# A change to a kernel

A Trainium2 kernel in raw Bass. Each change is traced through the code before it is run; then its result is given, and at the end why.

## The inputs

From the reference program:

~~~python
D_MODEL = 1024
BATCH = 1
SEQ = 1024
DEPTH = 1
DEC_BATCH = 8
DEC_SEQ = 4
PAST_LEN = 4096
PAGE_SIZE = 128
N_HEADS = 8
HEAD_DIM = 64
ATT_WIDTH = N_HEADS * HEAD_DIM
Q_BLOCK = 128
CONV_CH = D_MODEL // 2
CONV_WIDTH = 31
PEER_HEADS = 8
N_KEYS = 128
N_EXPERTS = N_KEYS * N_KEYS
PEER_KEY_DIM = 256
HALF_KEY = PEER_KEY_DIM // 2
TOPK = 16
PEER_BLOCK = 128
PLE_DIM = 256
RMS_EPS = 1e-6
LN_EPS = 1e-5
IN_SPLITS = (ATT_WIDTH, 2 * ATT_WIDTH, 3 * ATT_WIDTH, 3 * ATT_WIDTH + N_HEADS,
             3 * ATT_WIDTH + N_HEADS + CONV_CH, 3 * ATT_WIDTH + N_HEADS + 2 * CONV_CH,
             3 * ATT_WIDTH + N_HEADS + 2 * CONV_CH + D_MODEL)
IN_COLS = 3 * ATT_WIDTH + N_HEADS + 2 * CONV_CH + 2 * D_MODEL
kernel_name = 'fox_conformer_peer_hybrid_step'
F32 = jnp.float32
~~~

The reference program's inputs, by name, type and shape:

~~~text
x_prompt: float32 [1, 1024, 1024]
x_sample: float32 [8, 4, 1024]
cache_k: float32 [1, 320, 128, 8, 64]
cache_v: float32 [1, 320, 128, 8, 64]
cache_lf: float32 [1, 320, 128, 8]
state_conv: float32 [1, 8, 30, 512]
page_table: int32 [8, 32]
p_prompt: float32 [1, 1, 1024, 256]
p_sample: float32 [1, 8, 4, 256]
g_mix: float32 [1, 1024]
w_in: float32 [1, 1024, 4616]
b_f: float32 [1, 8]
w_dw: float32 [1, 31, 512]
b_dw: float32 [1, 512]
ln_g: float32 [1, 512]
ln_b: float32 [1, 512]
w_conv_proj: float32 [1, 512, 1024]
w_att_proj: float32 [1, 512, 1024]
w_out: float32 [1, 1024, 1024]
g_ffn: float32 [1, 1024]
w_pq: float32 [1, 1024, 2048]
sub_keys: float32 [1, 2, 128, 128]
exp_u: float32 [1, 16384, 1024]
exp_v: float32 [1, 16384, 1024]
g_ple: float32 [1, 1024]
w_ple: float32 [1, 256, 1024]
w_ple_gate: float32 [1, 1024, 1024]
g_final: float32 [1024]
~~~

## The kernel

This version passes the check below. Parts that the changes do not touch are left out, as marked.

~~~python
import numpy as np
import concourse.bass as bass
from concourse import mybir
from contextlib import ExitStack
F32 = mybir.dt.float32
F32R = mybir.dt.float32r
I32 = mybir.dt.int32
U32 = mybir.dt.uint32
ACT = mybir.ActivationFunctionType
ALU = mybir.AluOpType
AX = mybir.AxisListType
ds = bass.ds
P = 128
D = 1024
KD = D // P
SEQ = 1024
NT = SEQ // P
BD, SD = 8, 4
NS = BD * SD
T = SEQ + NS
# ... lines 21 to 24 left out
AC = AW // P
HPC = P // DH
CC = 512
CK = CC // P
# ... lines 29 to 31 left out
NPAGES = 32
PH, NK, TOPK = 8, 128, 16
SLOTS = PH * TOPK
PLE = 256
# ... lines 36 to 44 left out
WS = 4
GRP = 4
# ... lines 47 to 49 left out
V_MIX, V_PLE, V_BDW, V_LNG, V_LNB = 0, 8, 16, 20, 24
# ... lines 51 to 57 left out
def hold(eng, sem, value, passed):
    eng.wait_ge(sem, value)
    eng.sem_inc(passed, 1)
class Steps:
    def __init__(self, eng, sem):
        self.eng, self.sem, self.n = eng, sem, 0
# ... lines 64 to 86 left out
    def sb(self, name, shape, dt=F32):
        t = self.ctx.enter_context(self.nc.sbuf_tensor(f"{self.stage}_{name}", shape, dt))
        self.end = self.nc.sbuf_base
        return t
    def placed(self, name, shape, dt=F32):
        t = self.sb(name, shape, dt)
        return t, self.end - 4 * int(np.prod(shape[1:]))
    def over(self, name, shape, dt, at):
        return self.nc.alloc_sbuf_tensor_at(f"{self.stage}_{name}", shape, dt, offset=at)
    def ps(self, name, shape=(P, 512)):
        return self.ctx.enter_context(self.nc.psum_tensor(f"{self.stage}_ps_{name}", list(shape), F32))
    def sem(self, name):
        self.sems.append(self.ctx.enter_context(self.nc.semaphore(f"{self.stage}_{name}")))
        return self.sems[-1]
    def block(self):
        return self.ctx.enter_context(self.nc.Block())
# ... lines 103 to 114 left out
        block = s.block()
# ... lines 116 to 138 left out
        def _(pool):
            pool.memset(sh.ident[:, :], 0.0).then_inc(e["zeroed"], 1)
            pool.wait_ge(e["zeroed"], 1)
            pool.affine_select(out=sh.ident[:, :], in_=sh.ident[:, :], compare_op=ALU.not_equal, fill=1.0,
                               base=0, pattern=[[-1, P]], channel_multiplier=1).then_inc(e["const"], 1)
            pool.memset(sh.ones[:, :], 1.0).then_inc(e["const"], 1)
            pool.memset(sh.zeros[:, :], 0.0).then_inc(e["const"], 1)
# ... lines 146 to 199 left out
                dve.tensor_scalar(ssq[0:n, t:t + 1], ssq[0:n, t:t + 1], 1.0 / D, RMS_EPS, ALU.mult, ALU.add).then_inc(e["shifted"], 1)
# ... lines 201 to 210 left out
def w_view(w):
    return w[0].rearrange("(k p) n -> p k n", p=P)
def project_inputs(nc, sh, io, uT, u_at, qkvT, z, gp, gs, ring_at, split_at, spare_at):
# ... lines 214 to 217 left out
    NQ, N = 3 * AC, len(start)
    HB = BD // 2
    with Scope(nc, "inproj") as s:
        ring = s.over("w", [P, WS, KD, P], F32, ring_at)
# ... lines 222 to 232 left out
        loaded = [s.sem(f"w_loaded{j}") for j in range(WS)]
# ... lines 234 to 236 left out
        block = s.block()
# ... lines 238 to 361 left out
        self.io = io
        self.ring = s.over("pages", [P, 4, QUAD, AW], F32, PAGES_AT)
# ... lines 364 to 407 left out
        block = s.block()
# ... lines 409 to 485 left out
        def _(act):
            act.activation(qkvT[:, 0:AC, :], qkvT[:, 0:AC, :], ACT.Copy, scale=SCALE).then_inc(e["q_scaled"], 1)
            act.wait_ge(e["z_ready"], 1)
            act.activation(a[:, :], a[:, :], ACT.Exp).then_inc(e["exp_ready"], 1)
            act.wait_ge(e["exp_ready"], 1)
            act.activation(a[:, :], a[:, :], ACT.Ln, bias=1.0).then_inc(e["exp_ready"], 1)
            for t in range(NT + 1):
                n = P if t < NT else NS
                act.wait_ge(e["k_turned"], t + 1)
                act.activation(ktok[0:n, t, :], kb[t % 2][0:n, :], ACT.Copy).then_inc(e["k_copied"], 1)
# ... lines 496 to 566 left out
    uses = []
# ... lines 568 to 600 left out
        pT = s.sb("probsT", [P, 2, NT, P])
# ... lines 602 to 605 left out
        ring = pages.ring
# ... lines 607 to 615 left out
        sb_, tb, ob = s.ps("s", (P, SEQ)), s.ps("t"), s.ps("o")
# ... lines 617 to 622 left out
        loaded = [s.sem(f"qk_loaded{b}") for b in range(2)]
# ... lines 624 to 627 left out
        block = s.block()
# ... lines 629 to 632 left out
        def split(q):
            g, x = q // STEPS, q % STEPS % KSTEPS
            return g, x // GRP, x % GRP
# ... lines 636 to 710 left out
            def turn_keys(q, pair):
                r = stage_of(q)
                if pair == 0:
                    pe.wait_ge(page_in[r], 16 * QUAD * (q // 4 + 1))
                for c in (2 * pair, 2 * pair + 1):
                    take_x(c % 2, ("key", AC * q + c))
                    for p in range(QUAD):
                        last = pe.transpose(xt[c % 2][:, p * P:(p + 1) * P], ring[:, r, p, c * P:(c + 1) * P], sh.ident[:, :])
                    last.then_inc(x_turned[c % 2], 1)
# ... lines 720 to 787 left out
            def turn(n, half):
                qb = n % NT
                u = (("low", "high")[half], n)
                if u not in use_at:
                    return
                pe.wait_ge(e["exp_ready"], n + 1)
                take_t(u)
                for kb in range(4 * half, min(4 * half + 4, qb + 1)):
                    last = pe.transpose(tb[:, (kb - 4 * half) * P:(kb - 4 * half + 1) * P], sc[:, n % 2, kb * P:(kb + 1) * P], sh.ident[:, :])
                last.then_inc(e["t_turned"], 1)
# ... lines 798 to 1051 left out
NA = 3
TA = NA * P
TB = T - TA
CB = TB // 2
def first_tokens(nc, sh, io, attT, yT, u2A):
    wi, wo = w_view(io["w_in"]), w_view(io["w_out"])
    proj = (w_view(io["w_att_proj"]), w_view(io["w_conv_proj"]))
    NG2 = 2 * KD
    with Scope(nc, "first") as s:
# ... lines 1061 to 1072 left out
        ob = [[s.ps(f"o{b}{f}") for f in range(2)] for b in range(2)]
# ... lines 1074 to 1076 left out
        g_loaded, p_loaded = ([s.sem(f"{x}_loaded{j}") for j in range(4)] for x in ("gate", "proj"))
# ... lines 1078 to 1081 left out
        block = s.block()
        xp = io["x_prompt"][0].rearrange("(t p) d -> t p d", p=P)
        @block.sync
        def _(sp):
# ... lines 1086 to 1117 left out
        def _(pool):
            for y in range(NG2):
                pool.wait_ge(g_loaded[y % 4], 16 * (y // 4) + 16)
                if y >= 2:
                    pool.wait_ge(e["gate_ready"], y - 1)
                pool.tensor_copy(high[:, y % 2, :, :], gw[:, y % 4, :, :]).then_inc(e["w_high"], 1)
                pool.wait_ge(e["w_high"], y + 1)
                pool.tensor_tensor(low[:, y % 2, :, :], gw[:, y % 4, :, :], high[:, y % 2, :, :], ALU.subtract).then_inc(e["w_split"], 1)
        @block.tensor
        def _(pe):
            def gate(y):
# ... lines 1129 to 1169 left out
            def turn(t):
                pe.wait_ge(e["normed"], t + 1)
                if t >= 2:
                    pe.wait_ge(e["low_copied"], t - 1)
                    pe.wait_ge(e["high_copied"], t - 1)
                for k in range(KD):
                    last = pe.transpose(pb[2 * (t % 2) + k // 4][:, (k % 4) * P:(k % 4 + 1) * P], u[:, t, k * P:(k + 1) * P], sh.ident[:, :])
                last.then_inc(e["turned"], 1)
# ... lines 1178 to 1191 left out
        def _(act):
# ... lines 1193 to 1229 left out
        def _(dve):
# ... lines 1231 to 1282 left out
            for t in range(NA):
# ... lines 1284 to 1291 left out
                dve.tensor_scalar(ssq[:, t:t + 1], ssq[:, t:t + 1], 1.0 / D, RMS_EPS, ALU.mult, ALU.add).then_inc(e["shifted"], 1)
                if t >= 1:
                    evict(t - 1)
                dve.wait_ge(e["rooted"], t + 1)
                dve.reciprocal(rr[:, t:t + 1], ssq[:, t:t + 1]).then_inc(e["inverted"], 1)
                dve.wait_ge(e["inverted"], t + 1)
                dve.scalar_tensor_tensor(out=u[:, t, :], in0=h[:, t, :], scalar=rr[:, t:t + 1], in1=gain[:, :],
# ... lines 1299 to 1400 stand in the diff
    NC_ = 70
# ... lines 1402 to 1411 left out
    def tiles_in(t):
        return 16 * (t + 1) if t < NT else 16 * NT + 16 * REP
    def v_begin(t):
        return (P * t + LAG) // TOPK
# ... lines 1416 to 1430 stand in the diff
            return V, v % NV, v_in[v % NV], v // NV, v - NV
        at, lap = (v - VX) % (NU + NV), (v - VX) // (NU + NV)
        if at < NV:
            return V, at, v_in[at], VX // NV + lap, (v - NV if lap == 0 else v - NU - NV)
# ... lines 1435 to 1448 stand in the diff
        return OUT + y * 4 // 3
    def turn_slot(l):
# ... lines 1451 to 1468 stand in the diff
                place(("proj", x), slot)
        for y in range(2 * NLATE):
            if out_slot(y) == slot:
                place(("out", y), slot)
        for l in range(NLATE):
            if turn_slot(l) == slot:
                place(("turn", 2 * l), slot)
                place(("turn", 2 * l + 1), slot)
    PK = PLE // P
# ... lines 1478 to 1485 stand in the diff
        sbase = s.sb("sbase", [P, TOPK])
# ... lines 1487 to 1495 left out
        xst = s.sb("x_rows", [P, D])
        ssq, rr = s.sb("ssq", [P, 2, NT + 1]), s.sb("r", [P, 2, NT + 1])
# ... lines 1498 to 1507 stand in the diff
        wg = s.over("w_gate", [P, KD, D], F32, at)
        wp = s.over("w_ple", [P, PK, D], F32, at + 4 * KD * D)
        h2 = s.over("h", [P, 2, D], F32, at + 4 * (KD + PK) * D)
        at = mix_at
        woB, wkB = s.over("late_w_out", [P, KD, D], F32, at), s.over("late_keys", [P, 2, KD, 4 * P], F32, at)
# ... lines 1513 to 1519 stand in the diff
        wb = [s.ps(f"w{i}") for i in range(3)]
        names = ("piece_ready sc_read x_loaded xb_made tv_ready gate_done idx_ready idx_turned idxT_ready "
# ... lines 1522 to 1535 stand in the diff
        late_stored = [s.sem(f"late_rows_stored{b}") for b in range(2)]
        u_in, v_in = sh.u_loaded, sh.v_loaded
        block = s.block()
        spread4 = spread[:, :, :].rearrange("p g (m c) -> p g m c", c=NS)
        QS = NS // 4
        def late_cols(c, start=0):
            return slice(start + c * CB, start + (c + 1) * CB)
        def late_rows(l):
            return rows[NA + l], slice(l * P, l * P + rows[NA + l])
        def made(eng, *piece):
# ... lines 1546 to 1551 stand in the diff
            return [(x[g * NS:g * NS + QS], g) for g in range(4)]
        @block.sync
        def _(sp):
# ... lines 1555 to 1584 left out
            def load_weights():
                made(sp, "job", NJOB - 1)
                for l in (NLATE - 2, NLATE - 1):
                    sp.wait_ge(*stored_rows(l))
# ... lines 1589 to 1606 stand in the diff
                sp.wait_ge(e["y_made"], t + 1)
                if t < NT:
                    sp.dma_start(io["y_prompt"][0, t * P:(t + 1) * P, :], yout[:, :]).then_inc(y_stored, 16)
                else:
# ... lines 1611 to 1622 stand in the diff
            def load_late_x(l):
                t = NA + l
                if l >= 2:
                    sp.wait_ge(e["late_normed"], l - 1)
# ... lines 1627 to 1645 left out
            def load_late_keys(q):
                if q < 2:
# ... lines 1648 to 1669 stand in the diff
                for i in range(2, KD):
# ... lines 1671 to 1679 left out
                        load_late_keys(q)
# ... lines 1681 to 1688 stand in the diff
        @block.gpsimd
        def _(pool):
            pool.iota(iota[:, :], [[1, NC_]], base=0, channel_multiplier=0, allow_small_or_imprecise_dtypes=True)\
                .then_inc(e["iota_made"], 1)
            def gather_u(n, k):
# ... lines 1694 to 1698 left out
                h = n - PH * tile_of(n)
# ... lines 1700 to 1709 stand in the diff
                if before is None:
# ... lines 1711 to 1718 left out
            for n in range(NTICK):
# ... lines 1720 to 1722 left out
                for k in range(TOPK):
                    if n < NUNIT:
                        gather_u(n, k)
# ... lines 1726 to 1731 stand in the diff
                if use_of[piece]:
                    pe.wait_ge(bank_free[bank_of[piece]], use_of[piece])
                return bank[bank_of[piece]]
            def score(j):
# ... lines 1736 to 1743 stand in the diff
                    evicted(pe, "turn", 2 * l)
                    evicted(pe, "turn", 2 * l + 1)
                    x, w, tok = u2B, wkB, late_rows(l)[1]
                out = take("job", j)
# ... lines 1748 to 1753 stand in the diff
                    pe.wait_ge(e["late_u_loaded"], 32)
# ... lines 1755 to 1775 left out
            def late_turn(y):
# ... lines 1777 to 1782 left out
                last.then_inc(e["piece_ready"], 1)
            def front(slot):
# ... lines 1785 to 1790 stand in the diff
# ... lines 1791 to 1815 left out
            def weigh(v):
                t, m = min(v // P, NT), (v - P * min(v // P, NT)) // 4
                final = m == (NS if t < NT else QS) - 1
                for g in range(4):
                    ring, at, sem, lap, before = v_slot(v + g)
# ... lines 1821 to 1826 left out
                for f in range(2):
                    for g in range(4):
                        ring, at, sem, lap, before = v_slot(v + g)
# ... lines 1830 to 1838 left out
                pe.wait_ge(e["p_loaded"], tiles_in(t))
# ... lines 1840 to 1850 left out
            def gate(t, f):
# ... lines 1852 to 1861 left out
# ... lines 1862 to 1869 stand in the diff
# ... lines 1870 to 1887 left out
        def _(act):
            def take_job(j):
# ... lines 1890 to 1894 left out
                act.activation(scst[0:n, j % 2, :], bank[b][0:n, :], ACT.Copy).then_inc(bank_free[b], 1)
# ... lines 1896 to 1901 stand in the diff
                    evicted(act, "proj", x - 2)
                b = bank_of[("gate", x)]
                act.activation(sgB[:, x % 2, :], bank[b][:, 0:CB], ACT.Sigmoid).then_inc(bank_free[b], 1)
# ... lines 1905 to 1908 left out
            def late_take(y):
# ... lines 1910 to 1912 left out
                b = bank_of[("turn", y)]
# ... lines 1914 to 1921 stand in the diff
# ... lines 1922 to 1946 left out
            def spread_weights(t):
# ... lines 1948 to 1952 left out
                act.activation(spread[:, :, 0:(each - 1) * (NS + 1) + 1:NS + 1],
                               tb[:, P:P + 4 * each].rearrange("p (g m) -> p g m", g=4), ACT.Copy).then_inc(e["spread_made"], 1)
# ... lines 1955 to 1961 stand in the diff
            def scale_gate():
                act.wait_ge(e["weights_loaded"], 48)
                for k in range(KD):
                    act.activation(wg[:, k, :], wg[:, k, :], ACT.Copy, scale=sh.vec[:, V_PLE + k:V_PLE + k + 1])\
                        .then_inc(e["wg_scaled"], 1)
            def root(t):
                act.wait_ge(e["shifted"], t + 1)
# ... lines 1969 to 1974 stand in the diff
                if t >= 1:
                    act.wait_ge(e["ple_ready"], 2 * t)
                for f in range(2):
                    last = act.activation(u3T[:, 4 * f:4 * f + 4, :], wb[f][:, :].rearrange("p (k n) -> p k n", n=P), ACT.Copy)
                last.then_inc(e["u3T_made"], 1)
                act.activation(pT[:, :, :], wb[2][:, 0:PK * P].rearrange("p (k n) -> p k n", n=P), ACT.Copy).then_inc(e["pT_made"], 1)
# ... lines 1981 to 1985 left out
# ... lines 1986 to 1994 stand in the diff
# ... lines 1995 to 2001 left out
                for t in range(NT + 1):
                    if n == v_begin(t):
# ... lines 2004 to 2013 stand in the diff
# ... lines 2014 to 2026 left out
        def _(dve):
            st = Steps(dve, e["chain"])
            dve.wait_ge(e["iota_made"], 1)
            def pick(n):
# ... lines 2031 to 2047 left out
                at, spans = 0, []
# ... lines 2049 to 2091 left out
            def late_weigh(x):
                i, c, r = x // 4, x // 2 % 2, x % 2
                evicted(dve, "gate", x)
# ... lines 2095 to 2107 stand in the diff
                for f in range(2):
# ... lines 2109 to 2117 left out
                dve.tensor_scalar(late_ssq[0:n, l:l + 1], late_ssq[0:n, l:l + 1], 1.0 / D, RMS_EPS, ALU.mult, ALU.add)                    .then_inc(e["late_shifted"], 1)
# ... lines 2119 to 2130 left out
            def front(slot):
                for x in range(NHALF):
                    if mix_slot(x) + 2 == slot:
                        late_weigh(x)
                for l in range(NLATE):
                    if out_slot(2 * l + 1) + 2 == slot:
                        late_sum(l)
                    if out_slot(2 * l + 1) + 4 == slot:
                        late_norm(l)
# ... lines 2140 to 2149 left out
            def take_indices(t):
# ... lines 2151 to 2154 left out
                dve.tensor_copy(idxT[:, t % 2, 0:w], tb[:, 0:w]).then_inc(e["idxT_ready"], 1)
            def add_sums(t):
                h = h2[:, t % 2, :]
                dve.wait_ge(e["y_copied"], t + 1)
# ... lines 2159 to 2169 stand in the diff
            def invert(t):
                dve.wait_ge(e["rooted"], t + 1)
                dve.reciprocal(rr[:, 0, t:t + 1], ssq[:, 0, t:t + 1]).then_inc(e["inverted"], 1)
# ... lines 2173 to 2186 left out
            def finish(t):
# ... lines 2188 to 2190 left out
                if t >= 1:
# ... lines 2192 to 2197 stand in the diff
                if n + LEAD < NUNIT:
# ... lines 2199 to 2217 left out
def program(nc, io):
    with Scope(nc, "all") as s:
        sh = Shared()
        sh.ident, sh.ones, sh.zeros = s.sb("ident", [P, P]), s.sb("ones", [P, P]), s.sb("zeros", [P, 512])
        sh.vec, sh.wdw, sh.bf = s.sb("vec", [P, NVEC]), s.sb("wdw", [P, CWID * CK]), s.sb("bf", [H, 1])
        sh.q_s = nc.dram_tensor("q_rows", (H, DH + 2, SEQ), F32, kind="Internal").ap()
        sh.k_s = nc.dram_tensor("k_rows", (H, DH + 2, SEQ), F32, kind="Internal").ap()
        sh.cum_s = nc.dram_tensor("cum_rows", (2, NG, H, GRP * SD), F32, kind="Internal").ap()
        sh.ex_s = nc.dram_tensor("decay_rows", (NG, P, H, PAGE), F32, kind="Internal").ap()
        sh.u_f = nc.dram_tensor("normed_features", (P, KD, T), F32, kind="Internal").ap()
        sh.h_s = nc.dram_tensor("residual_rows", (NT + 1, P, D), F32, kind="Internal").ap()
# ... lines 2229 to 2235 stand in the diff
        sh.v_loaded = [s.sem(f"v_loaded{i}") for i in range(8)]
        with Scope(nc, "mix") as m:
            attT, att_at = m.placed("attT", [P, AC, T])
            yT, y_at = m.placed("yT", [P, CK, T])
            with Scope(nc, "heads") as hd:
# ... lines 2241 to 2252 left out
                attention(nc, sh, io, qkvS, vtok, attT, taps, pages)
# ... lines 2254 to 2261 stand in the diff
_OUTS = [("y_prompt", (1, SEQ, D)), ("y_sample", (BD, SD, D)), ("k_prompt", (1, 1, SEQ, H, DH)),
# ... lines 2263 to 2281 left out
~~~

## The check

Each version is built for the chip and then run in the instruction-level simulator with its race detector on. The run must end, and the outputs must be finite and agree with the reference within bounds. A version can fail by a data race, a semaphore race, a deadlock, NaN or inf, wrong values, a read of memory that it has not written, or a refusal by the build. The simulator fills memory that was never written with NaN and refuses most reads of bytes that still belong to an earlier tile. The race detector takes semaphore waits and drains, with what follows from them, as order. Queue order serves between TensorE's matmuls and transposes, except in the row-tile case below; on another engine it does not order a compute instruction's write after an earlier compute instruction's read, whatever the distance. It also counts as data races, when nothing orders them, two engines on one PSUM bank and 32-partition quadrant, reads included; two matmuls from different row tiles of one tiling mode into one bank and quadrant; and two Pool instructions in which different Q7 cores both read or both write the same 16 partitions, the cores being counted from each operand's start partition. A wait on an engine's compute instruction covers its earlier compute instructions. Most reads of SBUF or PSUM bytes last written under another tensor's name are refused, padding included.

## Change 1, to the kernel above

~~~diff
--- before.py
+++ after.py
@@ -1299,102 +1299,7 @@
                                          op0=ALU.mult, op1=ALU.mult).then_inc(e["normed"], 1)
             evict(NA - 1)
 REP = P // NS
-def key_weights(nc, sh, io):
-    w = w_view(io["w_pq"])
-    NQ = 2 * PH
-    HK = KD // 2
-    with Scope(nc, "keys") as s:
-        wk, wk_at = s.placed("wk", [P, 4, KD, 4 * P])
-        ring = s.sb("w", [P, WS, KD, P])
-        wT = s.sb("wT", [P, 2, KD, P])
-        sk, skT = s.sb("sk", [P, 2, P]), s.sb("skT", [P, 2, P])
-        tb = [[s.ps(f"t{b}{f}") for f in range(2)] for b in range(2)]
-        ob = [[s.ps(f"o{b}{f}") for f in range(2)] for b in range(2)]
-        loaded = [s.sem(f"w_loaded{j}") for j in range(WS)]
-        names = "sk_loaded sk_turned sk_copied turned multiplied passed_s"
-        e = {n: s.sem(n) for n in names.split()}
-        wT_made = [s.sem("wT_made_act"), s.sem("wT_made_dve")]
-        wk_made = [s.sem("wk_made_act"), s.sem("wk_made_dve")]
-        passed = [s.sem("passed_a"), s.sem("passed_v")]
-        block = s.block()
-        @block.sync
-        def _(sp):
-            def one(i, j):
-                sp.dma_start(ring[:, j, :, :], w[:, :, ds((WS * i + j) * P, P)]).then_inc(loaded[j], 16)
-            sp.dma_start(sk[:, :, :], io["sub_keys"][0].rearrange("a n d -> n a d")).then_inc(e["sk_loaded"], 16)
-            for j in range(WS):
-                one(0, j)
-            with sp.Fori(1, NQ // WS) as i:
-                for j in range(WS):
-                    hold(sp, e["turned"], WS * i + j + 1 - WS, e["passed_s"])
-                    one(i, j)
-                for made in wk_made:
-                    hold(sp, made, WS * i + 2, e["passed_s"])
-                sp.dma_start(sh.wk_s[ds(i - 1, 1)].rearrange("a p n -> p (a n)"),
-                             wk[:, ds(i - 1, 1), :, :].rearrange("p a k n -> p (a k n)")).then_inc(sh.keys_stored, 16)
-            for made in wk_made:
-                sp.wait_ge(made, NQ + 2)
-            sp.dma_start(sh.wk_s[3], wk[:, 3, :, :].rearrange("p k n -> p (k n)")).then_inc(sh.keys_stored, 16)
-        @block.tensor
-        def _(pe):
-            for x in wT_made + wk_made:
-                pe.sem_inc(x, 2)
-            pe.sem_inc(e["multiplied"], 2)
-            pe.wait_ge(e["sk_loaded"], 16)
-            for a in range(2):
-                last = pe.transpose(ob[0][0][:, a * P:(a + 1) * P], sk[:, a, :], sh.ident[:, :])
-            last.then_inc(e["sk_turned"], 1)
-            pe.wait_ge(e["sk_copied"], 1)
-            def turn(i, j):
-                n = WS * i + j
-                pe.wait_ge(loaded[j], 16 * i + 16)
-                for f in range(2):
-                    pe.wait_ge(wT_made[f], n + 1)
-                    for k in range(HK):
-                        last = pe.transpose(tb[j % 2][f][:, k * P:(k + 1) * P], ring[:, j, HK * f + k, :], sh.ident[:, :])
-                last.then_inc(e["turned"], 1)
-            def multiply(i, j):
-                n = WS * i + j
-                for f in range(2):
-                    pe.wait_ge(wT_made[f], n + 3)
-                    pe.wait_ge(wk_made[f], n + 1)
-                    for k in range(HK):
-                        last = pe.matmul(ob[j % 2][f][:, k * P:(k + 1) * P], wT[:, j % 2, HK * f + k, :], skT[:, j % 2, :],
-                                         start=True, stop=True)
-                last.then_inc(e["multiplied"], 1)
-            with pe.Fori(0, NQ // WS) as i:
-                turn(i, 0)
-                for j in range(WS):
-                    if j + 1 < WS:
-                        turn(i, j + 1)
-                    multiply(i, j)
-        def copies(eng, f, copy):
-            def take_turned(i, j):
-                n = WS * i + j
-                eng.wait_ge(e["multiplied"], n + 1)
-                hold(eng, e["turned"], n + 1, passed[f])
-                copy(wT[:, j % 2, HK * f:HK * f + HK, :], tb[j % 2][f][:, :].rearrange("p (k n) -> p k n", n=P)).then_inc(wT_made[f], 1)
-            def take_product(i, j):
-                n = WS * i + j
-                hold(eng, e["multiplied"], n + 3, passed[f])
-                copy(wk[:, ds(i, 1), HK * f:HK * f + HK, j * P:(j + 1) * P].rearrange("p a k n -> p (a k) n"),
-                     ob[j % 2][f][:, :].rearrange("p (k n) -> p k n", n=P)).then_inc(wk_made[f], 1)
-            with eng.Fori(0, NQ // WS) as i:
-                take_turned(i, 0)
-                for j in range(WS):
-                    if j + 1 < WS:
-                        take_turned(i, j + 1)
-                    take_product(i, j)
-        @block.scalar
-        def _(act):
-            copies(act, 0, lambda o, i: act.activation(o, i, ACT.Copy))
-        @block.vector
-        def _(dve):
-            dve.wait_ge(e["sk_turned"], 1)
-            dve.tensor_copy(skT[:, :, :], ob[0][0][:, 0:2 * P].rearrange("p (a n) -> p a n", n=P)).then_inc(e["sk_copied"], 1)
-            copies(dve, 1, dve.tensor_copy)
-    return wk, wk_at
-def experts(nc, sh, io, attT, yT, mix_at, u2A, u2_at, wk, wk_at):
+def experts(nc, sh, io, attT, yT, mix_at, u2A, u2_at):
     NU, NV = 8, 8
     LEAD = 2
     LAG = P + 8
@@ -1416,15 +1321,19 @@
     def v_end(t):
         return (tokens_to(t) - 1 + LAG) // TOPK
     def tail_at(t):
-        return v_end(t) + {0: 6, 1: 2}.get(t, 0) if t < NT else v_end(t) + 1
+        return {0: 24, 1: 28, 2: 33}.get(t, v_end(t)) if t < NT else v_end(t) + 1
+    def h_at(t):
+        return {0: 16, 1: 23, 2: 31}.get(t, tail_at(t) - 2)
+    def p_at(t):
+        return {0: 25, 1: 29, 2: 34}.get(t, tail_at(t) - 2)
     TAIL = (1, 2, 3, 4, 5, 5, 6, 7, 8)
     def tail_step(t, x):
         if t == NT - 1:
             return tail_at(t) + (0, 0, 0, 1, 1, 1, 1, 1, 2)[x]
+        if x == 0 and t < 3:
+            return v_end(t) + (2, 1, 1)[t]
         return tail_at(t) + (TAIL[x] if t < NT else 0)
     SUM, NORM, TURN, GATE0, GATE1, PLE0, PLE1, ROOT2, FINISH = range(9)
-    def rows_at(t):
-        return tail_at(t) - 2 if t else tail_at(t)
     VX = TOPK * NUNIT - LAG
     def v_slot(v):
         if v < VX:
@@ -1435,14 +1344,17 @@
         return U, at - NV, u_in[at - NV], TOPK * NUNIT // NU + lap, (None if lap == 0 else v - NU - NV)
     NTICK = v_end(NT) + 1
     LAST = tail_at(NT)
-    FIRST = ((0, 0), (0, 1), (1, 0), (2, 0), (1, 1), (2, 1), (0, 2), (1, 2), (2, 2), (0, 3), (1, 3), (2, 3))
+    FIRST = ((0, 0), (0, 1), (1, 0), (2, 0), (0, 2), (1, 1), (2, 1), (0, 3), (1, 2), (2, 2), (1, 3), (2, 3))
+    FIRST_SLOT = (-2, -1, 0, 1, 4, 5, 6, 9, 10, 11, 12, 13)
+    CHUNK_SLOT = {8: 1, 9: 2, 10: 2, 11: 3, 12: 6, 13: 7, 14: 7, 15: 8}
+    HK = KD // 2
     JOBS = FIRST + tuple((t, q) for q in range(4) for t in range(NA, NT + 1))
     NFIRST, NJOB = len(FIRST), len(JOBS)
     NLATE = NT + 1 - NA
     NHALF = 4 * KD
-    MIX, OUT, SCORE = 6, 41, 58
+    MIX, OUT, SCORE = 12, 47, 64
     def job_slot(j):
-        return j - 2 if j < NFIRST else SCORE + (j - NFIRST) * 4 // 3
+        return FIRST_SLOT[j] if j < NFIRST else SCORE + (j - NFIRST) * 4 // 3
     def mix_slot(x):
         return MIX + x
     def out_slot(y):
@@ -1451,18 +1363,37 @@
         return out_slot(2 * l + 1) + 6
     WLOAD = job_slot(NJOB - 1) // 4
     order, bank_of, use_of = {}, {}, {}
-    last_in, uses = [-5, -4, -3, -2, -1], [0] * 5
+    last_in, uses, free_at = [-5, -4, -3, -2, -1], [0] * 5, [-9] * 5
     def place(piece, slot):
-        bank = min(range(5 if slot < 30 else 3), key=lambda b: last_in[b])
+        kind, x = piece
+        until = {"gate": slot + 1, "proj": slot + 2, "out": out_slot(x | 1) + 2}.get(kind, slot + 1)
+        bank = min(range(5 if slot < 30 else 3), key=lambda b: (free_at[b], last_in[b]))
+        free_at[bank] = until
         order[piece], bank_of[piece], use_of[piece] = len(order) + 1, bank, uses[bank]
         last_in[bank] = len(order)
         uses[bank] += 1
-    place(("job", 0), -2)
+    def place_keys(n0):
+        for n in range(n0, n0 + 5):
+            for f in range(2):
+                if n < n0 + 4:
+                    place(("kt", 2 * n + f), -1)
+            for f in range(2):
+                if n > n0:
+                    place(("km", 2 * (n - 1) + f), -1)
+    place(("sk", 0), -1)
+    place_keys(0)
+    place(("job", 0), -1)
+    place_keys(4)
     place(("job", 1), -1)
     for slot in range(job_slot(NJOB - 1) + 1):
         for j in range(2, NJOB):
             if job_slot(j) == slot:
                 place(("job", j), slot)
+        for n in range(8, 16):
+            if CHUNK_SLOT[n] == slot:
+                for kind in ("kt", "km"):
+                    for f in range(2):
+                        place((kind, 2 * n + f), slot)
         for x in range(NHALF):
             if mix_slot(x) == slot:
                 place(("gate", x), slot)
@@ -1478,8 +1409,8 @@
     with Scope(nc, "exp") as s:
         V, V_at = s.placed("V", [P, NV, D])
         U = s.sb("U", [P, NU, D])
-        assert V_at == wk_at
-        wkA = wk[:, 0:2, :, :]
+        wkA = s.over("first_keys", [P, 2, KD, 4 * P], F32, V_at)
+        prow = s.sb("p_rows", [P, PLE])
         sc, s2 = s.sb("scores", [P, 3, 2, P]), s.sb("s2", [P, 2, P])
         scst = s.sb("score_rows", [P, 2, 512])
         sv, si, sif = s.sb("sv", [P, 2, TOPK]), s.sb("si", [P, 2, TOPK], U32), s.sb("sif", [P, 2, TOPK])
@@ -1498,10 +1429,12 @@
         late_ssq, late_r = s.sb("late_ssq", [P, NLATE]), s.sb("late_r", [P, NLATE])
         ysb = s.sb("y", [P, D])
         uB, late_at = s.placed("late_u", [P, KD, TB])
-        mB = s.sb("late_m", [P, KD, TB])
+        mB, m_at = s.placed("late_m", [P, KD, TB])
         zw, work_at = s.placed("late_w", [P, 2, 24, P])
-        sgB, tmpB = attT[:, 0:2, 0:CB], attT[:, 2, 0:CB]
+        sgB, tmpB = attT[:, 0:2, 0:CB], [attT[:, 2 + g, 0:CB] for g in range(2)]
         u2B = s.over("late_u2", [P, KD, TB], F32, late_at)
+        kw, wT = s.over("keys_w", [P, 4, KD, P], F32, work_at), s.over("keys_turned", [P, 2, KD, P], F32, work_at + 16 * KD * P)
+        sk, skT = s.over("sub_keys", [P, 2, P], F32, m_at), s.over("sub_keys_turned", [P, 2, P], F32, m_at + 8 * P)
         xB, uO = s.over("late_x", [P, 2, D], F32, work_at), s.over("late_n", [P, 2, D], F32, work_at + 8 * D)
         gain, junk = s.over("late_gain", [P, D], F32, work_at + 16 * D), s.over("late_junk", [P, D], F32, work_at + 20 * D)
         at = s.end - 4 * (KD + PK + 2) * D
@@ -1513,7 +1446,7 @@
         u3, u3T = s.over("u3", [P, D], F32, at), s.over("u3T", [P, KD, P], F32, at + 4 * D)
         sg, mix = s.over("sg", [P, D], F32, at + 8 * D), s.over("mix", [P, D], F32, at + 12 * D)
         yout, gfin = s.over("y_out", [P, D], F32, at + 16 * D), s.over("g_final", [P, D], F32, at + 20 * D)
-        prow, pT = s.over("p_rows", [P, PLE], F32, at + 24 * D), s.over("p_turned", [P, PK, P], F32, at + 24 * D + 4 * PLE)
+        pT = s.over("p_turned", [P, PK, P], F32, at + 24 * D)
         tb = s.ps("t")
         xb = s.ps("x", (P, D))
         yb = [s.ps(f"y{f}") for f in range(2)]
@@ -1522,14 +1455,15 @@
                  "u_free v_free gelu_done w_ready w_turned spread_made y_ready y_copied chain iota_made spread_zeroed "
                  "weights_loaded wg_scaled h_loaded p_loaded sum_made square_made shifted rooted inverted u3_made u3_turned u3T_made pT_made "
                  "gate_ready ple_ready sg_made mixed added square2_made shifted2 rooted2 inverted2 y_made "
-                 "late_u_loaded late_out_loaded late_gain_loaded late_mixed late_squared late_shifted late_rooted late_inverted late_normed")
+                 "sk_loaded late_u_loaded late_out_loaded late_gain_loaded late_mixed late_squared late_shifted late_rooted late_inverted late_normed")
         e = {n: s.sem(n) for n in names.split()}
         sc_loaded = [s.sem(f"sc_loaded{i}") for i in range(3)]
         job_stored = [s.sem(f"job_stored{i}") for i in range(2)]
         y_stored = s.sem("y_stored")
         bank = wb + yb
         bank_free = [s.sem(f"bank_free{b}") for b in range(5)]
-        first_keys = [s.sem(f"first_keys_loaded{b}") for b in range(2)]
+        kw_loaded = [s.sem(f"keys_w_loaded{b}") for b in range(4)]
+        keys_stored = [s.sem(f"keys_stored{b}") for b in range(2)]
         late_keys = [s.sem(f"late_keys_loaded{b}") for b in range(2)]
         late_w = [s.sem(f"late_w_loaded{b}") for b in range(2)]
         late_x = [s.sem(f"late_x_loaded{b}") for b in range(2)]
@@ -1546,6 +1480,25 @@
             eng.wait_ge(e["piece_ready"], order[piece])
         def evicted(eng, *piece):
             eng.wait_ge(bank_free[bank_of[piece]], use_of[piece] + 1)
+        def quarter_made(eng, q):
+            evicted(eng, "km", 8 * q + 6)
+            evicted(eng, "km", 8 * q + 7)
+        def take_turned_keys(eng, copy, y):
+            n, f = y // 2, y % 2
+            made(eng, "kt", y)
+            if n >= 2:
+                made(eng, "km", y - 4)
+            b = bank_of[("kt", y)]
+            copy(wT[:, n % 2, HK * f:HK * f + HK, :], bank[b][:, :].rearrange("p (k n) -> p k n", n=P)).then_inc(bank_free[b], 1)
+        def take_keys(eng, copy, y):
+            n, f = y // 2, y % 2
+            made(eng, "km", y)
+            if n in (8, 12):
+                made(eng, "job", max(j for j in range(NFIRST) if JOBS[j][1] == n // 4 - 2))
+                eng.wait_ge(keys_stored[n // 4 % 2], 16)
+            b = bank_of[("km", y)]
+            copy(wkA[:, n // 4 % 2, HK * f:HK * f + HK, n % 4 * P:(n % 4 + 1) * P],
+                 bank[b][:, :].rearrange("p (k n) -> p k n", n=P)).then_inc(bank_free[b], 1)
         def stored_rows(l):
             return late_stored[l % 2], 32 * (l // 2 + 1)
         def sample_rows(x):
@@ -1589,18 +1542,24 @@
                 sp.dma_start(wg[:, :, :], w_view(io["w_ple_gate"])).then_inc(e["weights_loaded"], 16)
                 sp.dma_start(wp[:, :, :], w_view(io["w_ple"])).then_inc(e["weights_loaded"], 16)
                 sp.dma_start(gfin[:, :], io["g_final"].rearrange("(a d) -> a d", a=1).to_broadcast([P, D])).then_inc(e["weights_loaded"], 16)
-            def load_rows(t):
+            def load_h(t):
                 if t >= 2:
                     sp.wait_ge(e["y_made"], t - 1)
+                if t == 0:
+                    for l in (NLATE - 2, NLATE - 1):
+                        sp.wait_ge(*stored_rows(l))
+                if t < NT:
+                    sp.dma_start(h2[:, t % 2, :], sh.h_s[t]).then_inc(e["h_loaded"], 16)
+                else:
+                    for x, g in sample_rows(h2[:, t % 2, :]):
+                        sp.dma_start(x, sh.h_s[t, g * QS:(g + 1) * QS]).then_inc(e["h_loaded"], 16)
+            def load_p(t):
                 if t >= 1:
                     sp.wait_ge(e["u3_turned"], t)
                 if t < NT:
-                    sp.dma_start(h2[:, t % 2, :], sh.h_s[t]).then_inc(e["h_loaded"], 16)
                     sp.dma_start(prow[:, :], io["p_prompt"][0, 0, t * P:(t + 1) * P, :]).then_inc(e["p_loaded"], 16)
                 else:
                     ps = io["p_sample"][0].rearrange("b s d -> (b s) d")
-                    for x, g in sample_rows(h2[:, t % 2, :]):
-                        sp.dma_start(x, sh.h_s[t, g * QS:(g + 1) * QS]).then_inc(e["h_loaded"], 16)
                     for x, g in sample_rows(prow[:, :]):
                         sp.dma_start(x, ps[g * QS:(g + 1) * QS, :]).then_inc(e["p_loaded"], 16)
             def store_tokens(t):
@@ -1611,12 +1570,18 @@
                     ys = io["y_sample"].rearrange("b s d -> (b s) d")
                     for x, g in sample_rows(yout[:, :]):
                         sp.dma_start(ys[g * QS:(g + 1) * QS, :], x).then_inc(y_stored, 16)
-            def load_first_keys(q):
-                made(sp, "job", max(j for j in range(NFIRST) if JOBS[j][1] == q - 2))
-                sp.dma_start(wkA[:, q % 2, :, :].rearrange("p k n -> p (k n)"), sh.wk_s[q]).then_inc(first_keys[q % 2], 16)
+            def load_keys(n):
+                if n >= 4:
+                    made(sp, "kt", 2 * (n - 4) + 1)
+                sp.dma_start(kw[:, n % 4, :, :], w_view(io["w_pq"])[:, :, n * P:(n + 1) * P]).then_inc(kw_loaded[n % 4], 16)
+            def store_keys(q):
+                quarter_made(sp, q)
+                sp.dma_start(sh.wk_s[q], wkA[:, q % 2, :, :].rearrange("p k n -> p (k n)")).then_inc(keys_stored[q % 2], 16)
             def load_late_w(i):
                 if i >= 2:
                     made(sp, "proj", 4 * (i - 2) + 3)
+                else:
+                    made(sp, "km", 31)
                 for at, w, k, col in ((0, io["w_in"], KD, COL_GA), (8, io["w_att_proj"], AC, 0),
                                       (12, io["w_in"], KD, COL_GC), (20, io["w_conv_proj"], CK, 0)):
                     sp.dma_start(zw[:, i % 2, at:at + k, :], w_view(w)[:, :, col + i * P:col + (i + 1) * P]).then_inc(late_w[i % 2], 16)
@@ -1648,22 +1613,36 @@
                     made(sp, "out", 2 * NLATE - 1)
                 else:
                     made(sp, "job", NFIRST + NLATE * (q - 2) + NLATE - 1)
+                sp.wait_ge(keys_stored[q % 2], 16 * (q // 2 + 1))
                 sp.dma_start(wkB[:, q % 2, :, :].rearrange("p k n -> p (k n)"), sh.wk_s[q]).then_inc(late_keys[q % 2], 16)
+            sp.dma_start(sk[:, :, :], io["sub_keys"][0].rearrange("a n d -> n a d")).then_inc(e["sk_loaded"], 16)
+            for n in range(4):
+                load_keys(n)
             load_x(0)
-            sp.wait_ge(sh.keys_stored, 64)
+            for n in range(4, 8):
+                load_keys(n)
             load_scores(0)
             load_scores(1)
+            store_keys(0)
+            for n in range(8, 12):
+                load_keys(n)
             load_scores(2)
-            for c in range(2):
-                sp.dma_start(uB[:, 4 * c:4 * c + 4, :], sh.u_f[:, 4 * c:4 * c + 4, TA:T]).then_inc(e["late_u_loaded"], 16)
-            load_late_w(0)
-            load_late_w(1)
+            store_keys(1)
             for n in range(LAST + 1):
-                for q in (2, 3):
-                    if n == q - 2:
-                        load_first_keys(q)
+                if n == 1:
+                    for x in range(12, 16):
+                        load_keys(x)
                 if n + 3 < NUNIT:
                     load_scores(n + 3)
+                if n == 1:
+                    store_keys(2)
+                    for c in range(2):
+                        sp.dma_start(uB[:, 4 * c:4 * c + 4, :], sh.u_f[:, 4 * c:4 * c + 4, TA:T]).then_inc(e["late_u_loaded"], 16)
+                if n == 2:
+                    load_late_w(0)
+                    store_keys(3)
+                if n == 3:
+                    load_late_w(1)
                 for t in range(NT):
                     if n == PH * t + 1:
                         load_x(t + 1)
@@ -1681,8 +1660,10 @@
                 if n == WLOAD:
                     load_weights()
                 for t in range(NT + 1):
-                    if n == rows_at(t):
-                        load_rows(t)
+                    if n == h_at(t):
+                        load_h(t)
+                    if n == p_at(t):
+                        load_p(t)
                     if n == tail_step(t, FINISH):
                         store_tokens(t)
             sp.wait_ge(y_stored, tiles_in(NT))
@@ -1700,10 +1681,17 @@
                 pool.indirect_dma_start(U[:, r % NU, :], None, io["exp_u"][0],
                                         bass.IndirectOffsetOnAxis(idx[:, tile_of(n) % 2, h * TOPK + k:h * TOPK + k + 1], 0))\
                     .then_inc(u_in[r % NU], 16)
+            def late_add(x):
+                m = mB[:, x // 4, late_cols(x // 2 % 2)]
+                evicted(pool, "proj", x - 1)
+                evicted(pool, "proj", x)
+                pool.tensor_tensor(m, m, tmpB[x // 2 % 2], ALU.add).then_inc(e["late_mixed"], 1)
             def gather_v(v):
                 t, j = min(v // P, NT), v - P * min(v // P, NT)
                 if v == 0:
                     made(pool, "job", NFIRST - 1)
+                    for b in range(2):
+                        pool.wait_ge(keys_stored[b], 32)
                 if j == 0:
                     pool.wait_ge(e["idxT_ready"], t + 1)
                 ring, at, sem, lap, before = v_slot(v)
@@ -1726,6 +1714,9 @@
                     v = TOPK * n + k - LAG
                     if 0 <= v < NTOK:
                         gather_v(v)
+                    for x in range(1, NHALF, 2):
+                        if k % 4 == 3 and mix_slot(x) + 4 == 4 * n + k // 4:
+                            late_add(x)
         @block.tensor
         def _(pe):
             def take(*piece):
@@ -1736,8 +1727,7 @@
                 t, q = JOBS[j]
                 n, l = rows[t], t - NA
                 if t < NA:
-                    if q >= 2:
-                        pe.wait_ge(first_keys[q % 2], 16)
+                    quarter_made(pe, q)
                     x, w, tok = u2A, wkA, slice(t * P, t * P + n)
                 else:
                     pe.wait_ge(late_keys[q % 2], 16 * (q // 2 + 1))
@@ -1748,6 +1738,36 @@
                 for k in range(KD):
                     last = pe.matmul(out[0:n, :], x[:, k, tok], w[:, q % 2, k, :], start=k == 0, stop=k == KD - 1)
                 last.then_inc(e["piece_ready"], 1)
+            def turn_sub_keys():
+                pe.wait_ge(e["sk_loaded"], 16)
+                out = take("sk", 0)
+                for a in range(2):
+                    last = pe.transpose(out[:, a * P:(a + 1) * P], sk[:, a, :], sh.ident[:, :])
+                last.then_inc(e["piece_ready"], 1)
+            def turn_keys(y):
+                n, f = y // 2, y % 2
+                pe.wait_ge(kw_loaded[n % 4], 16 * (n // 4 + 1))
+                out = take("kt", y)
+                for k in range(HK):
+                    last = pe.transpose(out[:, k * P:(k + 1) * P], kw[:, n % 4, HK * f + k, :], sh.ident[:, :])
+                last.then_inc(e["piece_ready"], 1)
+            def multiply_keys(y):
+                n, f = y // 2, y % 2
+                if y == 0:
+                    evicted(pe, "sk", 0)
+                evicted(pe, "kt", y)
+                out = take("km", y)
+                for k in range(HK):
+                    last = pe.matmul(out[:, k * P:(k + 1) * P], wT[:, n % 2, HK * f + k, :], skT[:, n % 2, :], start=True, stop=True)
+                last.then_inc(e["piece_ready"], 1)
+            def four_chunks(n0):
+                for n in range(n0, n0 + 5):
+                    for f in range(2):
+                        if n < n0 + 4:
+                            turn_keys(2 * n + f)
+                    for f in range(2):
+                        if n > n0:
+                            multiply_keys(2 * (n - 1) + f)
             def late_gate(x):
                 i, c, r = x // 4, x // 2 % 2, x % 2
                 if x == 0:
@@ -1785,6 +1805,12 @@
                 for j in range(2, NJOB):
                     if job_slot(j) == slot:
                         score(j)
+                for n in range(8, 16):
+                    if CHUNK_SLOT[n] == slot:
+                        for f in range(2):
+                            turn_keys(2 * n + f)
+                        for f in range(2):
+                            multiply_keys(2 * n + f)
                 for x in range(NHALF):
                     if mix_slot(x) == slot:
                         late_gate(x)
@@ -1862,8 +1888,11 @@
                 for k in range(PK):
                     last = pe.matmul(wb[(1, 0)[f]][:, :], pT[:, k, :], wp[:, k, half], start=k == 0, stop=k == PK - 1)
                 last.then_inc(e["ple_ready"], 1)
-            for j in range(2):
-                score(j)
+            turn_sub_keys()
+            four_chunks(0)
+            score(0)
+            four_chunks(4)
+            score(1)
             for n in range(LAST + 1):
                 for t in range(NT + 1):
                     if n == last_unit(t):
@@ -1896,6 +1925,14 @@
                 evicted(act, "job", j)
                 t, q = JOBS[j]
                 act.dma_start(sh.s_s[t, 0:n, q * 512:(q + 1) * 512], scst[0:n, j % 2, :]).then_inc(job_stored[j % 2], 16)
+            def copy(o, i):
+                return act.activation(o, i, ACT.Copy)
+            def low_chunks(n0):
+                for n in range(n0, n0 + 5):
+                    if n < n0 + 4:
+                        take_turned_keys(act, copy, 2 * n)
+                    if n > n0:
+                        take_keys(act, copy, 2 * (n - 1))
             def late_sigmoid(x):
                 made(act, "gate", x)
                 if x >= 2:
@@ -1914,8 +1951,14 @@
                 act.activation(u2B[:, 4 * f:4 * f + 4, tok], bank[b][:, :].rearrange("p (k n) -> p k n", n=P)[:, :, 0:n],
                                ACT.Copy).then_inc(bank_free[b], 1)
             def front(slot):
+                for n in range(8, 16):
+                    if CHUNK_SLOT[n] == slot:
+                        for f in range(2):
+                            take_turned_keys(act, copy, 2 * n + f)
+                        for f in range(2):
+                            take_keys(act, copy, 2 * n + f)
                 for j in range(2, NJOB):
-                    if job_slot(j) + 1 == slot:
+                    if max(job_slot(j) + (j >= NFIRST), 0) == slot:
                         take_job(j)
                 for x in range(NHALF):
                     if mix_slot(x) + 1 == slot:
@@ -1955,7 +1998,7 @@
             def take_sums(t):
                 act.wait_ge(e["y_ready"], t + 1)
                 if t >= 1:
-                    act.wait_ge(e["sum_made"], t)
+                    act.wait_ge(e["square_made"], t)
                 for f in range(2):
                     last = act.activation(ysb[:, f * 512:(f + 1) * 512], yb[f][:, :], ACT.Copy)
                 last.then_inc(e["y_copied"], 1)
@@ -1969,6 +2012,8 @@
                 act.activation(ssq[:, 0, t:t + 1], ssq[:, 0, t:t + 1], ACT.Sqrt).then_inc(e["rooted"], 1)
             def normalize(t):
                 act.wait_ge(e["inverted"], t + 1)
+                if t >= 1:
+                    act.wait_ge(e["u3_turned"], t)
                 act.activation(u3[:, :], h2[:, t % 2, :], ACT.Copy, scale=rr[:, 0, t:t + 1]).then_inc(e["u3_made"], 1)
             def take_turned(t):
                 act.wait_ge(e["u3_turned"], t + 1)
@@ -1986,9 +2031,11 @@
             def root_again(t):
                 act.wait_ge(e["shifted2"], t + 1)
                 act.activation(ssq[:, 1, t:t + 1], ssq[:, 1, t:t + 1], ACT.Sqrt).then_inc(e["rooted2"], 1)
+            low_chunks(0)
+            take_job(0)
+            low_chunks(4)
             take_x(0)
-            for j in range(2):
-                take_job(j)
+            take_job(1)
             for n in range(LEAD):
                 gates(n)
             for n in range(LAST + 1):
@@ -2004,10 +2051,10 @@
                         spread_weights(t)
                     if n == v_end(t):
                         take_sums(t)
+                front(4 * n + 2)
+                front(4 * n + 3)
                 if n + LEAD < NUNIT:
                     gates(n + LEAD)
-                front(4 * n + 2)
-                front(4 * n + 3)
                 if n == WLOAD + 2:
                     scale_gate()
                 for t in range(NT + 1):
@@ -2095,13 +2142,9 @@
                 made(dve, "proj", x)
                 b = bank_of[("proj", x)]
                 m = mB[:, i, late_cols(c)]
-                if x >= 3 and r:
-                    dve.wait_ge(e["late_mixed"], x // 2)
-                dve.tensor_tensor(tmpB if r else m, bank[b][:, 0:CB], sgB[:, x % 2, :], ALU.mult).then_inc(bank_free[b], 1)
-                if r:
-                    evicted(dve, "proj", x - 1)
-                    evicted(dve, "proj", x)
-                    dve.tensor_tensor(m, m, tmpB, ALU.add).then_inc(e["late_mixed"], 1)
+                if x >= 4 and r:
+                    dve.wait_ge(e["late_mixed"], x // 2 - 1)
+                dve.tensor_tensor(tmpB[x // 2 % 2] if r else m, bank[b][:, 0:CB], sgB[:, x % 2, :], ALU.mult).then_inc(bank_free[b], 1)
             def late_sum(l):
                 n, b = rows[NA + l], l % 2
                 dve.wait_ge(late_x[b], 16 * (l // 2 + 1))
@@ -2159,11 +2202,7 @@
                 dve.wait_ge(e["h_loaded"], tiles_in(t))
                 dve.tensor_tensor(h, ysb[:, :], h, ALU.add).then_inc(e["sum_made"], 1)
                 dve.wait_ge(e["sum_made"], t + 1)
-                if t == 0:
-                    made(dve, "job", NJOB - 1)
-                if t >= 1:
-                    dve.wait_ge(e["u3_turned"], t)
-                dve.tensor_tensor_reduce(out=u3[:, :], in0=h, in1=h, scale=1.0, scalar=0.0, op0=ALU.mult,
+                dve.tensor_tensor_reduce(out=ysb[:, :], in0=h, in1=h, scale=1.0, scalar=0.0, op0=ALU.mult,
                                          op1=ALU.add, accum_out=ssq[:, 0, t:t + 1]).then_inc(e["square_made"], 1)
                 dve.wait_ge(e["square_made"], t + 1)
                 dve.tensor_scalar(ssq[:, 0, t:t + 1], ssq[:, 0, t:t + 1], 1.0 / D, RMS_EPS, ALU.mult, ALU.add).then_inc(e["shifted"], 1)
@@ -2192,6 +2231,17 @@
                     dve.wait_ge(y_stored, 16 * t)
                 dve.scalar_tensor_tensor(out=yout[:, :], in0=h2[:, t % 2, :], scalar=rr[:, 1, t:t + 1], in1=gfin[:, :],
                                          op0=ALU.mult, op1=ALU.mult).then_inc(e["y_made"], 1)
+            def high_chunks(n0):
+                for n in range(n0, n0 + 5):
+                    if n < n0 + 4:
+                        take_turned_keys(dve, dve.tensor_copy, 2 * n + 1)
+                    if n > n0:
+                        take_keys(dve, dve.tensor_copy, 2 * (n - 1) + 1)
+            made(dve, "sk", 0)
+            b = bank_of[("sk", 0)]
+            dve.tensor_copy(skT[:, :, :], bank[b][:, 0:2 * P].rearrange("p (a n) -> p a n", n=P)).then_inc(bank_free[b], 1)
+            high_chunks(0)
+            high_chunks(4)
             for n in range(LEAD):
                 pick(n)
             for n in range(LAST + 1):
@@ -2229,7 +2279,6 @@
         sh.x_s = nc.dram_tensor("normed_rows", (NT + 1, P, D), F32, kind="Internal").ap()
         sh.s_s = nc.dram_tensor("score_rows", (NT + 1, P, 2 * PH * P), F32, kind="Internal").ap()
         sh.wk_s = nc.dram_tensor("key_weights", (4, P, KD * 4 * P), F32, kind="Internal").ap()
-        sh.keys_stored = s.sem("keys_stored")
         sh.bias_loaded = s.sem("bias_loaded")
         sh.lf_gathered = [s.sem(f"lf_gathered{g}") for g in range(NG)]
         sh.u_loaded = [s.sem(f"u_loaded{i}") for i in range(8)]
@@ -2254,8 +2303,7 @@
             region, u2_at = m.placed("first_u2", [P, 4, NS * NS])
             u2A = m.over("u2A", [P, KD, TA], F32, u2_at)
             first_tokens(nc, sh, io, attT, yT, u2A)
-            wk, wk_at = key_weights(nc, sh, io)
-            experts(nc, sh, io, attT, yT, att_at, u2A, u2_at, wk, wk_at)
+            experts(nc, sh, io, attT, yT, att_at, u2A, u2_at)
 _INS = ["x_prompt", "x_sample", "cache_k", "cache_v", "cache_lf", "state_conv", "page_table", "p_prompt", "p_sample",
         "g_mix", "w_in", "b_f", "w_dw", "b_dw", "ln_g", "ln_b", "w_conv_proj", "w_att_proj", "w_out", "g_ffn", "w_pq",
         "sub_keys", "exp_u", "exp_v", "g_ple", "w_ple", "w_ple_gate", "g_final"]
~~~

### Trace

1. The diff in order.
- `key_weights` goes, with its own scope, `sh.keys_stored` and `wk`.
- `tail_at`, `h_at`, `p_at` and `tail_step` reschedule the tail; `rows_at` is split.
- `FIRST` is reordered, and `FIRST_SLOT` and `CHUNK_SLOT` are new. MIX/OUT/SCORE become 12/47/64.
- `place` gains `free_at` and the pieces `sk`, `kt`, `km` over five banks.
- SBUF: `wkA` lies over V, `prow` is its own buffer, `kw`/`wT` lie over `late_w`, `sk`/`skT` over `late_m`, and `tmpB` is doubled.
- Semaphores `kw_loaded`, `keys_stored[2]` and `sk_loaded` are added.
- SP, PE, ACT and DVE build the key weights. Pool takes over the late add. The square now writes `ysb`.

2. Placement. `kw` is 4*8*128*4 = 16384 B at `work_at`. `wT` starts 16384 B in and takes 8192 B, ending at 24576, the size of `zw`. `sk` and `skT` take 1024 B each at `m_at`. `wkA` is 32768 B, the size of V. `prow` adds 1 KiB; the total cannot be formed because tiles are left out.

3. Does PE issue pieces in placed order? Placed: sk, keys 0..3, job 0, keys 4..7, job 1. PE: `turn_sub_keys`, `four_chunks(0)`, `score(0)`, `four_chunks(4)`, `score(1)`. Inside a slot, jobs come first, then kt, kt, km, km per chunk on both sides. `piece_ready` numbers agree.

4. First trips of the chunk pipeline. With equal `free_at` the banks rotate: sk b0, kt0 b1, kt1 b2, kt2 b3, kt3 b4, km0 b0, km1 b1. km0 waits for the sk and kt0 evictions. ACT takes kt0, kt2, km0, kt4, km2; DVE takes the odd halves. kt4 rewrites `wT` slot 0 only after `made(eng, "km", y - 4)`, which is km0. No cycle appears. The two engines share `bank_free`, but PE's `take` waits between two uses of a bank, so a count has one meaning.

5. Chunks 8..15 are taken by ACT alone. For n = 8 it writes the upper `wT` half last written by DVE for n = 6. Is that ordered? `made km 13` follows PE's `evicted(kt, 13)`, which closes it. `wkA` half 0 is rewritten after job 3, the last q = 0 job (slot 1, scored before chunk 8), and after `keys_stored[0]` reaches 16. Chunk 12 waits for job 6, the last q = 1 job, slot 6, before the chunk in the same slot. Job 4 (q = 2) is in slot 4, chunk 11 in slot 3; job 7 (q = 3) is in slot 9, chunk 15 in slot 8.

6. ACT takes chunk 8 before job 3 in slot 1, while PE does job 3 first. Could chunk 8 need job 3's bank? At slot 1 three banks have `free_at` 0 and job 2's has 1, while job 3's has 2. kt16, kt17 and km16 take the three, and km17 takes job 2's, evicted in slot 0. No cycle. Slot 2 starts with job 3's bank, evicted by then.

7. SP order. `load_keys(4..7)` wait for kt 1, 3, 5, 7 before any score load. `load_scores(0)` needs job 0, which PE does after chunk 3. `store_keys(0)` needs km 6 and km 7. `load_keys(8..11)` wait for kt 9, 11, 13, 15. At n = 1, keys 12..15 wait for kt up to 23, in slot 3. `load_scores(4)` wants head 4, job 4, slot 4. At n = 2 `load_late_w(0)` waits for km 31 in slot 8, the first slot of PE's tick 2, and DVE already has scores 4. `load_scores(6)` at n = 3 needs job 7, slot 9. The first gate is slot 12. SP never waits on something behind its own later load.

8. `km 31` also protects `skT` and `sk` under `mB`: DVE's first write to `mB` follows proj 0, which follows the `zw` load. `kw` and `wT` under `zw` are closed by the same wait. Each `kw_loaded[n % 4]` has one DMA in flight, since the next waits for kt of the previous lap.

9. V over `wkA`. Pool's first gather waits for job 11 and both `keys_stored` at 32. ACT's writes come before the stores through `quarter_made`, so writers, PE readers and DMA readers are all covered.

10. Pool's late add. It works on SBUF only, fp32, all from partition 0, so the cores keep their partitions. It waits for both proj evictions. DVE at x = 5 rewrites `tmpB[0]` after `late_mixed` 1, which is late_add(1); x = 3 uses `tmpB[1]` first. Total increments remain 16. `attT[:, 3, 0:336]` lies below column 384, where late tokens start. The waits in front of `woB` are left out; the `tmpB` it replaces already lay in `attT`.

11. Can Pool and DVE block each other? late_add(x) is at slot 16+x, DVE's `late_weigh(x)` at 14+x. For x = 1: Pool tick 4, k = 7, DVE slot 15 in tick 3. For x = 31: Pool tick 11, k = 15, with that tick's gathers issued; DVE slot 45. DVE at x = 29 (slot 43) waits for late_add(25) at tick 10, k = 7, which needs V slots weighed in PE tick 9. No cycle.

12. Tail. v_end(0..2) = 16, 24, 32, so sums run at 18, 25, 33. `load_h(0)` at 16 writes the bytes of `late_gain`. Gain and junk sit 16384 and 20480 B into `late_w`, exactly `h2`'s two halves. Its waits on the last two stored rows cover both. The last late norm is slot 65, tick 16. Who issues that store, and whether SP reaches it before `load_h(0)`, is left out; this is not guessed at.

13. `load_h(2)` at SP tick 31 waits for `y_made` 1, made by DVE at tick 32. DVE there needs scores 34, which SP issued earlier in tick 31. It moves. Is `h_loaded` at 16 ambiguous with `load_h(1)`? SP tick 23 first needs DVE's pick 23 (tick 21), after its tick 18 wait. Closed.

14. The removed `made(dve, "job", NJOB - 1)` guarded `u3` over the late keys. The square now writes `ysb`, and `take_sums` waits for `square_made` instead of `sum_made`. ACT is now the first writer of `u3`, at tick 26; it took job 35 in slot 95 (tick 23) after `made`, so the read is ordered. `normalize` gained the `u3_turned` wait for later tiles. `load_p` has its own buffer and `u3_turned`.

15. Banks in the late part. At slot 62 turn 7 takes out 10's bank, freed by DVE's `late_sum(5)` in slot 63, the same tick 15. PE has to wait one slot ahead of itself. Whether DVE's dots in tick 15 need V slots behind PE's wait depends on interleaving that is left out; with one group of four weighed per slot, v 110 is already free. Similar waits at 54 and 57 are no tighter. Banks 3 and 4 stop at slot 30, while the first weighing starts about slot 34.

16. Weighing. No fault follows from the printed lines. The remaining risk is a cycle at steps 12 or 15. The riskiest new access is ACT's rewrite of `wkA` in chunks 8 and 12, closed by `made(eng, "job", ...)` with `eng.wait_ge(keys_stored[n // 4 % 2], 16)`. The forecast is a pass, with deadlock as the next candidate.

Verdict before the run: it passes the check (chance of passing: 75 in 100).

### Result

The version failed with a semaphore race.

~~~text
SemaphoreRace: DVE (I-36935) waits for semaphore $194 exp_h_loaded >= 112, which can be met by SP (I-14352) (incremented it to 112) and also by SP (I-14358) (incremented it to 128): on hardware the wait may pass after either.
~~~

## Trying a fix

The message names DVE's wait for `h_loaded` 112, which is `tiles_in(6)` in `add_sums(6)`; `load_h(6)` raises the count to 112 and `load_h(7)` to 128. The old `load_rows` waited for `u3_turned` t, hence for tile t-1's sum. The split gave that wait to `load_p` alone. `load_h(7)`, at SP tick 70, keeps only `y_made` 6, tile 5's finish at DVE tick 64, while `add_sums(6)` stands at tick 65. Score loads likely order the earlier tiles and have run out here. Step 13 checked only count 16. `load_h(8)` has the same gap: `y_made` 7 and `add_sums(7)` share tick 72. A repair must put each load behind the previous tile's wait; `sum_made` t does so directly.

~~~diff
--- before.py
+++ after.py
@@ -1544,4 +1544,6 @@
                 sp.dma_start(gfin[:, :], io["g_final"].rearrange("(a d) -> a d", a=1).to_broadcast([P, D])).then_inc(e["weights_loaded"], 16)
             def load_h(t):
+                if t >= 1:
+                    sp.wait_ge(e["sum_made"], t)
                 if t >= 2:
                     sp.wait_ge(e["y_made"], t - 1)
~~~

`add_sums(t - 1)` waits for its `h_loaded` count before it raises `sum_made` to t, so the next increment follows that wait for every tile. Deadlock is the new risk: for tiles 3 to 8, `load_p(t)` waits in the same SP tick for the later `u3_turned` t, and tiles 1 and 2 need sums from DVE ticks 18 and 25, before SP ticks 23 and 31. No space is added. A second hidden fault is the main doubt. Chance of passing: 85 in 100.

The patched version passed the check.

The pass bears out the shared count as the fault. The patch cures it, though it was not run on a chip. It gives up overlap between an `h2` load and the previous tile's sum. "A repair must put each load behind the previous tile's wait" is too strong: one semaphore per `t % 2` would serve, as `y_made` orders each half. The score-load remark and the gap at `load_h(8)` rest on left-out lines, and the tick numbers rest on `tokens_to`, which is left out as well.

## Why change 1 failed

A DMA's increment that a wait did not count is safe only if it is ordered after that wait, or after the increments the wait counted. Before the change, `u3_turned` in `load_rows` supplied the first order.

The Trainium skill's DMA page says a wait on a semaphore shared by two DMAs in flight can pass before the earlier one has landed. On a chip, `add_sums(6)` could thus read stale parts of `h2`.

The trace in hindsight. Step 13 went wrong. It asked "Is `h_loaded` at 16 ambiguous with `load_h(1)`?", closed that first trip through the score loads, and let it stand for every tile. That argument depends on `if n + 3 < NUNIT`, so it ends with the score loads, likely too early for the last `h2` loads. Running t = 6 through the same question would have shown that no printed wait orders `load_h(7)` after that tile's wait, since `y_made` 6 comes a tick too early.

Step 14 compared the removed guards and wrote "`load_p` has its own buffer and `u3_turned`", but never asked what the h load lost. The diff prints it: in `load_rows`, `sp.wait_ge(e["u3_turned"], t)` stood before the h DMA, and in `load_h` it is gone.

The candidate cycles of steps 12 and 15 were not the reported failure. The patched version keeps those slots and ticks, adds one wait on SP for each `load_h` from tile 1 on, and ran to the end.

To carry over. When a load is split in two and a wait goes with only one half, recheck each shared completion semaphore for every tile: the next DMA on it has to be ordered after the consumer's wait for the previous one, or after the increments which that wait counted. Include the last tiles, where other loads may have stopped supplying order.
